# A change to a kernel

A Trainium2 kernel in raw Bass. Each change is traced through the code before it is run; then its result is given, and at the end why.

## The inputs

From the reference program:

~~~python
D_MODEL = 2048
BATCH = 1
SEQ = 256
DEPTH = 1
N_BRANCHES = 3
POOL_WINDOWS = (2, 4, 8, 16)
N_POOL_GROUPS = 4
POOL_DIM = D_MODEL // 2
POOL_GROUP_DIM = POOL_DIM // N_POOL_GROUPS
CONV_DIM = D_MODEL // 2
CONV_WIDTH = 3
N_HEADS = 8
HEAD_DIM = 128
N_KV_HEADS = 2
GROUP = N_HEADS // N_KV_HEADS
ATTN_DIM = N_HEADS * HEAD_DIM
IDX_HEADS = 16
IDX_DIM = 64
TOPK_MAX = 256
Q_BLOCK = 128
NUM_BUCKETS = 32
MAX_EXACT = NUM_BUCKETS // 2
MAX_DISTANCE = 128
BRANCH_DIM = D_MODEL // 2
MLP_HIDDEN = 4 * D_MODEL
NORM_EPS = 1e-6
IN_SPLITS = (POOL_DIM, CONV_DIM, CONV_DIM, CONV_DIM, ATTN_DIM, N_KV_HEADS * HEAD_DIM,
             N_KV_HEADS * HEAD_DIM, IDX_HEADS * IDX_DIM, IDX_DIM, IDX_HEADS)
IN_WIDTH = sum(IN_SPLITS)
CTX_LEN = 256
GRID_W = 64
ATT_W = (3 * D_MODEL) // 4
N_Q_HEADS = ATT_W // HEAD_DIM
N_KV_HEADS_2 = 4
Q_PER_KV = N_Q_HEADS // N_KV_HEADS_2
KV_W = N_KV_HEADS_2 * HEAD_DIM
FNET_W = D_MODEL // 4
N_FNET_GROUPS = 4
FNET_GROUP = FNET_W // N_FNET_GROUPS
def setup_inputs(seed=0):
    out = dict(first_inputs(seed))
    for name, value in second_inputs(seed + 1).items():
        if name != "x":
            out[name + "_2"] = value
    return out
def setup_inputs(seed=0):
    import zlib
    import numpy as np
    out = dict(_drawn_inputs(seed))
    spreads = {}
    factors = {'ctx_2': 5.758,
     'b_ada_2': 8.0,
     'norm_g_2': 8.0,
     'q_norm_g_2': 8.0,
     'k_norm_g_2': 8.0,
     'final_g_2': 5.563}
    for name, (base, spread) in spreads.items():
        noise = np.random.default_rng([zlib.crc32(name.encode()), seed]).standard_normal(out[name].shape)
        drawn = base * np.exp(spread * noise) if base else spread * noise
        out[name] = __import__('jax').numpy.asarray(drawn.astype(out[name].dtype))
    for name, factor in factors.items():
        out[name] = (out[name] * factor).astype(out[name].dtype)
    return out
~~~

## The kernel

This version passes the check below. Parts that the changes do not touch are left out, as marked.

~~~python
import math
from collections import defaultdict
from contextlib import ExitStack
import numpy as np
import concourse.bass as bass
from concourse import mybir
from concourse.alu_op_type import AluOpType as ALU
ACT = mybir.ActivationFunctionType
AX = mybir.AxisListType.X
F32 = mybir.dt.float32
F32R = mybir.dt.float32r
D = 2048
EPS = 1e-6
KC = 2
NRAW = 5
# ... lines 16 to 20 left out
TURN_QK = ((6, 7), (5, 7), (5, 7), (5, 7), (5, 4))
# ... lines 22 to 35 left out
    rs = np.tile(np.stack([-si, si], 2).reshape(256, 128), (1, 4))
    rc = rc.reshape(2, 128, 512).transpose(1, 0, 2).reshape(128, 1024)
    rs = rs.reshape(2, 128, 512).transpose(1, 0, 2).reshape(128, 1024)
# ... lines 39 to 56 left out
        self.sem, self.n = sem, 0
    def up(self):
        self.n += 1
        return 1
# ... lines 61 to 105 left out
def program(nc, a, out, scratch_e, scratch_x):
    ctx = ExitStack()
    with ctx:
        ctx.enter_context(nc.allow_low_precision("float32 values are kept in two exact float32r parts"))
        jobs = job_list(a)
        chunks, of, given = [], {}, [0, 0]
        for i, j in enumerate(jobs):
            of[j.name] = j
            j.pair, j.first = i % 2, len(chunks)
# ... lines 115 to 119 left out
        NQ = len(chunks)
# ... lines 121 to 127 stand in the diff
            ada_after[q].append(n)
# ... lines 129 to 131 left out
        for q in range(NQ):
# ... lines 133 to 136 left out
        pe_at, act_at, dve_at = defaultdict(list), defaultdict(list), defaultdict(list)
        def side(table, q, part, *arg):
# ... lines 139 to 146 stand in the diff
            side(act_at, u - 2, "turn_x", u)
            side(dve_at, u - 2, "turn_x", u)
        side(pe_at, 7, "bias_row")
        side(dve_at, 8, "bias_row")
        units = [(1, par, i) for i in range(4) for par in range(2)] + [(0, par, i) for i in range(2) for par in range(2)]
        for u in range(12):
            q = of["vw"].end + 1 + 4 * (u // 2)
            if u % 2 == 0:
                side(pe_at, q, "index_dots", u)
            side(act_at, q + 1, "index_relu", u)
            side(dve_at, q + 1 + 2 * (u % 2), "index_sum", u)
        for tt in range(2):
# ... lines 159 to 187 left out
        for tt in range(2):
            side(dve_at, of["wo3"].end + tt, "x1_add", tt)
        for tt in range(2):
# ... lines 191 to 204 left out
        for s, q0, n in ((1, of["wo0"].first + 9, 1), (2, of["kc"].first + 6, 2), (3, of["vc"].first + 7, 2)):
# ... lines 206 to 255 left out
        raw = [sb(f"raw{i}", [128, KC, 512]) for i in range(NRAW)]
# ... lines 257 to 267 left out
        whi, wlo = split_buffers("whi", 64), split_buffers("wlo", 192)
        op0_at = line(64)
        op0h, op0l = sb("op0h", [128, 16, 256], F32R), sb("op0l", [128, 16, 256], F32R)
# ... lines 271 to 273 left out
        tmp = [sb(f"tmp{i}", [128, 512]) for i in range(6)]
        ident = sb("ident", [128, 128])
        vat = sb("vat", [128, 112])
        vbt = sb("vbt", [128, 114])
        csil = sb("csil", [128, 32])
        abt = sb("abt", [128, 32, 2])
# ... lines 280 to 285 stand in the diff
        stat = sb("stat", [128, 420])
# ... lines 287 to 289 left out
        def bg(name, shape, kb, dt=F32):
            return at(name, shape, big + int(kb * 1024), dt)
# ... lines 292 to 295 left out
        wi = bg("wi", [128, 2, 16], 13)
# ... lines 297 to 301 left out
        mk = bg("mk", [128, 2, 256], 26)
# ... lines 303 to 309 stand in the diff
        yah, yal = bg("yah", [128, 8, 256], 52, F32R), bg("yal", [128, 8, 256], 60, F32R)
        cm = bg("cm", [128, 2, 256], 68)
        oneh = bg("oneh", [128, 384], 70)
        vst = bg("vst", [128, 128], 71.5)
# ... lines 314 to 347 left out
        lo_of = {"x0": op0l, "x1": op0l, "x2": op0l, "pool": op1l, "conv": op1l, "mix": op1l, "hid0": op1l, "hid1": op1l, "hid2": op1l,
# ... lines 349 to 351 left out
        def col(name, n=2):
            if name not in columns:
                columns[name] = used[0]
                used[0] += n
                assert used[0] <= 420
            return stat[:, columns[name]:columns[name] + n]
# ... lines 358 to 363 stand in the diff
            return ctx.enter_context(nc.semaphore("s_" + name))
        s_raw = [sem(f"raw{i}") for i in range(NRAW)]
        s_hi, s_lo, s_pe = sem("chunk_high"), sem("chunk_low"), sem("chunk_done")
        s_pair = [sem("pair0_read"), sem("pair1_read")]
        s_ada, s_adam, s_adav, s_a5 = sem("ada_block"), [sem("gate_summed0"), sem("gate_summed1")], sem("gate_added"), sem("gate_bias")
        s_adaq, s_adaf = sem("ada_quarters"), sem("ada_folded")
# ... lines 370 to 382 stand in the diff
        s_v1 = sem("v1")
        s_winr, s_pwm, s_psc, s_phi, s_plo = sem("pool_window"), sem("pool_weight"), sem("pool_scaled"), sem("pool_high"), sem("pool_operand")
        s_cy, s_chi, s_clo = sem("conv_taps"), sem("conv_high"), sem("conv_operand")
# ... lines 386 to 408 left out
        norms = [("x0", 0), ("x0", 1), ("ctx", 0), ("ctx", 1), ("mixed", 0), ("mixed", 1), ("x1", 0), ("x1", 1), ("kc", 0), ("kc", 1),
                 ("mlp", 0), ("mlp", 1), ("x2", 0), ("x2", 1), ("k", 0), ("k", 1), ("qq0", 0), ("qq0", 1), ("qq1", 0), ("qq1", 1),
                 ("qq2", 0), ("qq2", 1), ("x3", 0), ("x3", 1)]
        norm_no = {v: i + 1 for i, v in enumerate(norms)}
        QK = ("kc", "k", "qq0", "qq1", "qq2")
        SILU = ("za0", "za1", "zb", "za2")
        ROWS = ("x0", "ctx", "x1", "x2")
        def norm_col(name, tt):
            w = 4 if name in QK else 1
            c = col(f"n_{name}{tt}", 2 * w)
            return c[:, 0:w], c[:, w:2 * w]
# ... lines 420 to 434 stand in the diff
                                         ("c_2", 16, "l (r c) -> (l r) c"), ("c_ctx_2", 16, "(r c) -> r c")):
                        sp.dma_start(vsu[r0:r0 + n, :], a[name] if pat is None else a[name].rearrange(pat, c=128)).then_inc(s_vb, 16)
                        r0 += n
                    sp.dma_start(vsu[82:114, :], a["b_ada_2"][:, 0:4096].rearrange("l (r c) -> (l r) c", c=128)).then_inc(s_vb, 16)
                if i >= NRAW:
                    was, mm = loads[i - NRAW]
                    if was == "w":
                        sp.wait_ge(s_lo, mm + 1)
                    else:
                        sp.wait_ge(s_ada, mm + 1)
# ... lines 445 to 468 left out
        def _(pool):
            def rstd(name, tt):
                r = norm_no[name, tt]
                dst = norm_col(name, tt)[1]
                pool.wait_ge(s_var, r)
                pool.tensor_tensor(dst, dst, mhalf[:, 0:dst.shape[-1]], ALU.pow).then_inc(s_rstd, 1)
            def ada_sum(j):
                g = gbc[:, 512 * (j - 8):512 * (j - 7)]
                pool.wait_ge(s_ada, 8 * j + 8)
                pool.partition_all_reduce(tmp[4 + j % 2][:, :], tmp[4 + j % 2][:, :], 128, bass.bass_isa.ReduceOp.add).then_inc(s_adam[j % 2], 1)
                pool.wait_ge(s_a5, 32)
                pool.wait_ge(s_adam[j % 2], 1 + (j - 8) // 2)
                pool.tensor_tensor(g, g, tmp[4 + j % 2][:, :], ALU.add).then_inc(s_adav, 1)
# ... lines 482 to 484 left out
            def totals2(i):
                pool.wait_ge(s_sum2, 2 * i + 2)
# ... lines 487 to 494 stand in the diff
            pool.dma_start(gqk[:, 0, :], a["q_norm_g_2"].partition_broadcast(128).rearrange("p a n -> p (a n)")).then_inc(s_gqk, 16)
# ... lines 496 to 504 stand in the diff
                           bass.AP(scratch_e.tensor, 8 * SKEW, [[384, 8], [0, 128], [1, 384]])).then_inc(s_skew, 16)
# ... lines 506 to 509 left out
            pool.dma_start(g1b[:, :], a["norm_gains"][0, 1:2, :].partition_broadcast(128).rearrange("p a n -> p (a n)")).then_inc(s_g1b, 16)
            for i in range(4):
                t, c = i // 2, 1024 * (i % 2)
                pool.wait_ge(s_pe, of["g20"].first + 8 + 6 * i)
# ... lines 514 to 570 left out
            for i in range(4):
                t, c = i // 2, 1024 * (i % 2)
                pool.wait_ge(s_pe, of["pa0"].first + 4 * i)
# ... lines 574 to 576 left out
            pool.wait_ge(s_pe, of["pa3"].end)
            pool.dma_start(fgb[:, :], a["final_g_2"].partition_broadcast(128)).then_inc(s_fgb, 16)
            ada_sum(11)
            rstd("x3", 0)
# ... lines 581 to 599 stand in the diff
                    turn_x0(u)
                    return
                src = (None, ctxs, macc, macc)[s]
                ps = bank[4 + u % 4]
                if kp == 0:
                    pe.wait_ge(s_rows, 2 * s)
                if kp >= 4:
                    pe.wait_ge(s_turned, u - 11)
                elif kp == 0 and s == 1:
                    pe.wait_ge(s_ya, 8)
                    pe.wait_ge(s_acol, 1)
                elif s == 2:
                    pe.wait_ge(s_turned, u - 11)
                elif kp == 0 and s == 3:
                    pe.wait_ge(s_qkr, 2)
                for i in range(4):
# ... lines 616 to 622 stand in the diff
                pe.wait_ge(s_oneh, 16)
                pe.wait_ge(s_relb, 16)
                pe.wait_ge(s_oper, 8)
                pe.matmul(bank[4][0:8, 0:384], a5[0:32, 0:8], oneh[0:32, :], start=True, stop=True).then_inc(s_erow, 1)
            def ada_fold():
                pe.wait_ge(s_adaq, 16)
                pe.matmul(bank[6][:, 0:256], foldm[:, :], quart[:, :, :, :], start=True, stop=True).then_inc(s_adaf, 1)
            def index_dots(u):
# ... lines 631 to 639 left out
                for j in range(nh):
                    for par in range(2):
                        lo = 64 * par
                        mm = pe.matmul(bank[4 + par][:, j * nk:(j + 1) * nk], qb[lo:lo + 64, nh * i + j, 128 * tt:128 * tt + 128],
# ... lines 644 to 646 left out
            def pool_weight(g):
# ... lines 648 to 652 left out
                for dt in range(2):
                    for ct in range(2):
                        mm = pe.matmul(bank[7][:, 256 * dt:256 * dt + 256], pw[:, g, ct, 128 * dt:128 * dt + 128],
# ... lines 656 to 697 left out
            def scores2(h):
# ... lines 699 to 711 left out
                for st in range(4):
                    keys, ps = slice(128 * (st % 2), 128 * (st % 2) + 128), bank[4 + 2 * e + st // 2][:, 256 * (st % 2):256 * (st % 2) + 256]
# ... lines 714 to 716 left out
                    mm = pe.matmul(ps, kl[:, kv, keys], qh, start=False, stop=True)
                mm.then_inc(s_sc2, 1)
            def values2(h):
# ... lines 720 to 723 left out
                for st in range(4):
                    vv = vx if st < 2 else vc
                    mm = pe.matmul(bank[4][:, 256 * e:256 * e + 256], vv[:, st % 2, 128 * kv:128 * kv + 128], keyed[e][:, st, :],
                                   start=st == 0, stop=st == 3)
                mm.then_inc(s_av2, 1)
            def fourier_t(g):
# ... lines 730 to 735 left out
                for tt in range(2):
                    mm = pe.matmul(bank[6][:, 256 * tt:256 * tt + 256], ub[:, tt, 128 * g:128 * g + 128], cst[:, tt, :], start=True, stop=True)
                mm.then_inc(s_ft, 1)
            def fourier_d(g):
# ... lines 740 to 742 left out
                for i in range(2):
# ... lines 744 to 750 stand in the diff
                if job.x in ("x0", "ctx", "x1", "x2"):
                    pe.wait_ge(s_oper, 8 * ("x0", "ctx", "x1", "x2").index(job.x) + k // 2 + 1)
                elif job.x == "pool":
                    pe.wait_ge(s_plo, k // 2 + 1)
                elif job.x == "conv":
                    pe.wait_ge(s_clo, k // 2 + 1)
                elif job.x == "ya":
                    pe.wait_ge(s_ya, k + 2)
                elif job.x == "mix":
                    pe.wait_ge(s_mix, k // 2 + 1)
                elif job.x == "att":
# ... lines 762 to 768 left out
            def chunk(q, tts=(0, 1), half=None):
# ... lines 770 to 772 left out
                h, l = whi[job.mode][q % NSPL], wlo[job.mode][q % NSPL]
                if k == 0 and job.before:
                    pe.wait_ge(s_pair[job.pair], job.before)
                elif job.name == "qi1" and k == 0:
# ... lines 777 to 782 stand in the diff
                    if q == 0:
                        pe.wait_ge((s_lo0, s_lo)[kk], 1)
                        pe.wait_ge((s_oper0, s_oper)[kk], 1)
                    ka, first, last = job.kt0 + k + kk, k + kk == 0, k + kk == job.nkt - 1
                    if job.mode == "T":
# ... lines 788 to 791 left out
                        for o, tt, c0, c1 in parts_of:
                            rows = slice(tt, 256, 2) if job.name == "ub" else slice(128 * tt, 128 * tt + 128)
# ... lines 794 to 796 left out
                            mm = pe.matmul(o, tl, h[:, kk, c0:c1], start=False, stop=last, skip_group_check=True)
                    else:
                        for m in range(job.n // 128):
                            o = banks[m // 2][:, 256 * (m % 2):256 * (m % 2) + 256]
                            wh, wl = h[:, kk, 128 * m:128 * m + 128], l[:, kk, 128 * m:128 * m + 128]
                            pe.matmul(o, wh, xh[:, ka, :], start=first and m % 2 == 0, stop=False, skip_group_check=True)
                            pe.matmul(o, wh, xl[:, ka, :], start=False, stop=False, skip_group_check=True)
                            mm = pe.matmul(o, wl, xh[:, ka, :], start=False, stop=last, skip_group_check=True)
                if half == 0:
                    if q == NQ - 1:
                        mm.then_inc(s_o2half, 1)
                elif 1 in tts:
                    mm.then_inc(s_pe, 1)
                elif q == NQ - 1:
                    mm.then_inc(s_o2first, 1)
            def warm(n):
# ... lines 813 to 827 stand in the diff
                    parts[name](*arg)
                chunk(q)
            for q in range(NQ - NSPL, NQ):
                chunk(q, (0,))
            for half in range(2):
                for q in range(NQ - NSPL, NQ):
# ... lines 834 to 839 stand in the diff
                act.wait_ge(s_raw[i], v)
                if q >= NSPL:
                    act.wait_ge(s_pe, q - NSPL + 1)
                act.activation(whi[job.mode][q % NSPL][:, :, 0:job.n], raw[i][:, :, 0:job.n], ACT.Copy).then_inc(s_hi, 1)
            def square(src, junk, name, tt):
                act.activation(junk, src[:, tt, :], ACT.Square, accum_out=norm_col(name, tt)[0]).then_inc(s_sumsq, 1)
            def ctx_square(tt):
                act.wait_ge(s_ctxin[tt], 32)
                if tt:
                    act.wait_ge(s_sumsq, 3)
                square(ctxs, ctxj[:, :], "ctx", tt)
            def x1_square(tt):
                act.wait_ge(s_x1, tt + 1)
                square(X, macc[:, tt, :], "x1", tt)
# ... lines 854 to 863 stand in the diff
                    turn_x0(u)
                    return
                ps, tm = bank[4 + u % 4], tmp[2 + u % 2]
                act.wait_ge(s_turn, u - 7)
                if kp >= 2:
                    act.wait_ge(s_oper, u - 1)
                if u == 8:
                    act.wait_ge(s_acol, 1)
                elif u == 24:
                    act.wait_ge(s_dnsq, 8)
                for j in range(2):
                    kt = 2 * kp + j
                    scale = (None, acol[:, kt, 1:2], vat[:, 32 + kt:33 + kt], acol[:, kt, 0:1])[s]
                    bias = (0.0, abt[:, kt, 1:2], 0.0, abt[:, kt, 0:1])[s]
                    i = act.activation(tm[:, 256 * j:256 * j + 256], ps[:, 256 * j:256 * j + 256], ACT.Identity, bias=bias, scale=scale)
                i.then_inc(s_turned, 1)
            def vectors_b():
                act.wait_ge(s_vbt, 1)
                act.activation(csil[:, :], vbt[:, 50:82], ACT.Sigmoid).then_inc(s_csig, 1)
            def index_relu(u):
# ... lines 884 to 887 left out
            def pool_scale(g):
# ... lines 889 to 891 left out
                for dt in range(2):
                    c = 2 * g + dt
                    act.activation(tmp[5][:, 256 * dt:256 * dt + 256], bank[7][:, 256 * dt:256 * dt + 256], ACT.Copy,
                                   scale=vbt[:, c:c + 1]).then_inc(s_psc, 1)
# ... lines 896 to 918 left out
            def turn_qk(s, tt):
                ps = bank[TURN_QK[s][tt]]
# ... lines 921 to 935 left out
            def softmax2_exp(h):
                p = keyed[h % 2]
                act.wait_ge(s_less2, h + 1)
                act.activation(p[:, :, :], p[:, :, :], ACT.Exp, scale=ATT_SCALE).then_inc(s_exp2, 1)
            def values2(h):
                act.wait_ge(s_atv, h + 1)
                act.activation(op1h[:, h, :], keyed[h % 2][:, 0, :], ACT.Copy).then_inc(s_ahi, 1)
            def fourier_t(g):
# ... lines 944 to 948 left out
                act.activation(tmp[4][:, :], bank[6][:, :], ACT.Copy).then_inc(s_ftr, 1)
# ... lines 950 to 956 stand in the diff
            def ep_copy(job, b0, b1):
                c = {"qi0": 0, "qi1": 4, "q0": 0, "q1": 4}[job.name]
                if job.name == "q0":
                    act.wait_ge(s_idx, 12)
                act.activation(qb[:, c:c + 2, :], half(b0), ACT.Copy).then_inc(s_pair[job.pair], 1)
            def ep_kk(job, b0, b1):
                act.activation(kt1[:, :, :], half(b0), ACT.Copy).then_inc(s_pair[job.pair], 1)
                act.activation(kid[:, :], b1[:, 0:256], ACT.Copy).then_inc(s_pair[job.pair], 1)
            def ep_vw(job, b0, b1):
                for tt, b in ((0, b0), (1, b1)):
                    act.activation(v1[:, tt, :], b[:, 0:256], ACT.Copy).then_inc(s_v1, 1)
# ... lines 968 to 1089 left out
            def ep_o2(job, b0, b1):
                c = job.arg
                for tt in range(2):
                    if c == 3 and tt == 1:
                        for i in range(2):
                            act.wait_ge(s_o2v, 8 + i)
                            act.activation(tmp[3][:, 256 * i:256 * i + 256], X2[:, 1, 1536 + 256 * i:1792 + 256 * i], ACT.Square,
                                           accum_out=col("x3_halves")[:, i:i + 1]).then_inc(s_o2sq, 1)
                        break
                    act.wait_ge(s_o2v, 2 * c + tt + 1)
                    act.activation(tmp[2 * (c % 2) + tt][:, :], X2[:, tt, 512 * c:512 * c + 512], ACT.Square,
                                   accum_out=ss_all[:, 2, tt, c:c + 1]).then_inc(s_o2sq, 1)
                if c == 3:
                    act.wait_ge(s_rstd, norm_no["x3", 1])
                    act.wait_ge(s_o2g, 6)
                    x = X2[:, 1, 0:768]
# ... lines 1106 to 1125 stand in the diff
                if q + AHEAD < NQ:
                    high(q + AHEAD)
                if q in ends and ends[q].ep in eps:
                    if q < NQ - 1:
                        act.wait_ge(s_pe, q + 1)
                    eps[ends[q].ep](ends[q], *pair_of(ends[q]))
        @block.vector
# ... lines 1133 to 1139 stand in the diff
                x, h = raw[landed["w", q][0]][:, :, 0:job.n], whi[job.mode][q % NSPL][:, :, 0:job.n]
                v.wait_ge(s_hi, q + 1)
                v.tensor_tensor(wlo[job.mode][q % NSPL][:, :, 0:job.n], x, h.bitcast(F32), ALU.subtract).then_inc(s_lo, 1)
# ... lines 1143 to 1171 left out
            def variance(name, tt, n):
                ss, rs = norm_col(name, tt)
                v.tensor_scalar(rs, ss, 1.0 / n, EPS, ALU.mult, ALU.add).then_inc(s_var, 1)
            def row_var(s, tt):
                v.wait_ge(s_sumsq, 2 * s + tt + 1)
                variance(ROWS[s], tt, D)
            def row_norm(s, tt):
# ... lines 1179 to 1196 stand in the diff
                if u == 8:
                    v.wait_ge(s_pe, of["b23"].end)
                v.wait_ge(s_turned, u - 7)
# ... lines 1200 to 1208 stand in the diff
                    v.tensor_tensor(csil[:, :], csil[:, :], vbt[:, 50:82], ALU.mult).then_inc(s_csil, 1)
                    v.wait_ge(s_csil, 1)
            def bias_row():
                v.wait_ge(s_erow, 1)
                v.tensor_copy(erow[0:8, :], bank[4][0:8, 0:384]).then_inc(s_erow_v, 1)
            def index_sum(u):
                tt, par, i = units[u]
                nh, nk = (2, 256) if tt else (4, 128)
                s, first = sc[:, tt, 0:nk], u in (0, 8)
# ... lines 1218 to 1236 left out
            def top_rounds(tt, r):
# ... lines 1238 to 1412 left out
            def turn_qk(s, tt):
                dst, h0, low = ((ktx, 0, ktxl), (qt, 0, qtl[0]), (qt, 4, qtl[1]), (qt, 8, qtl[2]))[s - 1]
# ... lines 1415 to 1427 left out
            def fourier_d(g):
# ... lines 1429 to 1436 left out
                v.tensor_tensor(tmp[5][:, 0:128], bank[7][:, 0:128], tmp[5][:, 256:384], ALU.add).then_inc(own.sem, own.up())
                v.tensor_tensor(tmp[5][:, 128:256], bank[7][:, 0:128], tmp[5][:, 256:384], ALU.subtract).then_inc(own.sem, own.up())
                v.wait_ge(own.sem, own.n)
# ... lines 1440 to 1446 stand in the diff
                     "softmax2_share": softmax2_share, "values2": values2, "fourier_d": fourier_d}
            def ep_copy(job, b0, b1):
                c = {"qi0": 2, "qi1": 6, "q0": 2, "q1": 6}[job.name]
                if job.name == "q0":
                    v.wait_ge(s_idx, 12)
                v.tensor_copy(qb[:, c:c + 2, :], half(b1)).then_inc(s_pair[job.pair], 1)
# ... lines 1453 to 1459 stand in the diff
                    v.memset(cz[:, :, 0:2], 0.0)
# ... lines 1461 to 1598 left out
            def ep_o2_last(job, b0, b1):
                v.wait_ge(s_adav, 4)
                tm, x, y = tmp[2], X2[:, 0, 1536:2048], tmp[0]
                pre, rs = norm_col("x3", 0)
# ... lines 1603 to 1625 left out
                ss = col("x3_halves")
                pre, rs = norm_col("x3", 1)
                v.wait_ge(s_o2sq, 8)
                v.tensor_scalar(pre, ss[:, 0:1], pre, None, ALU.add).then_inc(own.sem, own.up())
                v.wait_ge(own.sem, own.n)
                v.wait_ge(s_pe, job.end)
                columns(1)
                v.wait_ge(s_o2sq, 9)
                v.tensor_scalar(rs, ss[:, 1:2], pre, 1.0 / D, ALU.add, ALU.mult).then_inc(s_var, 1)
                v.wait_ge(s_rstd, norm_no["x3", 1])
                v.wait_ge(s_o2g, 9)
                v.tensor_scalar(X2[:, 1, 1536:2048], tmp[1][:, :], rs, None, ALU.mult).then_inc(s_fin, 1)
# ... lines 1638 to 1673 stand in the diff
                if q + AHEAD < NQ:
                    low(q + AHEAD)
                    for i in ada_after[q + AHEAD]:
                        ada(i)
                if q == NQ - 1:
                    ep_o2_last(ends[q], *pair_of(ends[q]))
                elif q in ends and ends[q].ep in eps:
                    v.wait_ge(s_pe, q + 1)
                    eps[ends[q].ep](ends[q], *pair_of(ends[q]))
_INS = ["x", "norm_gains", "w_in", "pool_w", "pool_scale", "conv_w", "rel_bias", "w_branch", "w_gate", "b_gate",
# ... lines 1684 to 1701 left out
~~~

## The check

Each version is built for the chip and then run in the instruction-level simulator with its race detector on. The run must end, and the outputs must be finite and agree with the reference within bounds. A version can fail by a data race, a semaphore race, a deadlock, NaN or inf, wrong values, a read of memory that it has not written, or a refusal by the build. The simulator fills memory that was never written with NaN and refuses most reads of bytes that still belong to an earlier tile. The race detector takes semaphore waits and drains, with what follows from them, as order. Queue order serves between TensorE's matmuls and transposes, except in the row-tile case below; on another engine it does not order a compute instruction's write after an earlier compute instruction's read, whatever the distance. It also counts as data races, when nothing orders them, two engines on one PSUM bank and 32-partition quadrant, reads included; two matmuls from different row tiles of one tiling mode into one bank and quadrant; and two Pool instructions in which different Q7 cores both read or both write the same 16 partitions, the cores being counted from each operand's start partition. A wait on an engine's compute instruction covers its earlier compute instructions. Most reads of SBUF or PSUM bytes last written under another tensor's name are refused, padding included.

## Change 1, to the kernel above

~~~diff
--- before.py
+++ after.py
@@ -121,7 +121,7 @@
         ends = {j.end - 1: j for j in jobs}
         ada_after = defaultdict(list)
         n = 0
-        for q in (list(range(of["qi1"].first + 2, of["vw"].first, 3)) + list(range(of["pool0"].first, NQ, 3)))[:13] + list(range(of["q0"].first + 2, NQ, 3))[:51]:
+        for q in (list(range(of["pool0"].first, of["cc0"].first, 3)) + list(range(of["cb0"].first, of["q0"].first, 5)))[:13] + list(range(of["q0"].first + 2, NQ, 3))[:51]:
             ada_after[q].append(n)
             n += 1
         for q in list(range(of["ga1"].first + 3, NQ, 3))[:31] + [of["ga1"].first + 99]:
@@ -139,8 +139,18 @@
             table[q].append((part, arg))
         side(pe_at, 5, "vectors_b")
         side(dve_at, 6, "vectors_b", 0)
-        side(act_at, 6, "vectors_b")
-        side(dve_at, 7, "vectors_b", 1)
+        side(act_at, 23, "vectors_b")
+        side(dve_at, 24, "vectors_b", 1)
+        for tt in range(2):
+            side(act_at, 8 + tt, "x0_square", tt)
+            side(dve_at, 8 + tt, "x0_var", tt)
+        side(dve_at, 10, "x0_diagonal")
+        side(pe_at, 11, "x0_spread")
+        side(dve_at, 11, "x0_spread")
+        for p, q in enumerate((12, 13, 14, 16, 17, 18, 20, 21)):
+            side(dve_at, q, "x0_norm", p)
+            side(act_at, q, "x0_high", p)
+            side(dve_at, q + 1, "x0_low", p)
         for u in range(2, 8):
             side(pe_at, u - 1, "turn_x", u)
         for u in range(3, 8):
@@ -280,6 +290,7 @@
         acol = sb("acol", [128, 16, 2])
         quad = sb("quad", [128, 4])
         a5 = tmp[5]
+        spread, diagonal, ones = tmp[4][:, 0:256], tmp[4][:, 256:512], tmp[5][:, 128:256]
         gqk = sb("gqk", [128, 2, 128])
         mhalf = sb("mhalf", [128, 4])
         recip = sb("recip", [128, 16])
@@ -303,7 +314,8 @@
         mx = bg("mx", [128, 16, 256], 28)
         cu = bg("cu", [128, 4, 256], 32)
         pw = bg("pw", [128, 4, 2, 256], 36)
-        junk0 = bg("junk0", [128, 2048], 36)
+        junk0 = bg("junk0", [128, 2048], 14)
+        x0t = bg("x0t", [128, 16, 256], 24)
         cz = bg("cz", [128, 4, 258], 44)
         gt = [bg(f"gt{i}", [128, 4, 256], 44 + 4 * i) for i in range(2)]
         x0 = bg("x0", [128, 2, 2048], 52)
@@ -358,6 +370,10 @@
         bank = [ctx.enter_context(nc.psum_tensor(f"ps{i}", [128, 512], F32)) for i in range(8)]
         def pair_of(job):
             return bank[2 * job.pair], bank[2 * job.pair + 1]
+        def turned_x0(u, j):
+            if u == 0:
+                return bank[4 + j][:, 0:256]
+            return bank[4 + (u + 1) % 4][:, 256 * j:256 * j + 256]
         def half(ps):
             return ps[:, :].rearrange("p (k t) -> p k t", k=2)
         def sem(name):
@@ -370,13 +386,16 @@
         s_acol = sem("ada_columns")
         s_dve = sem("dve_step")
         s_const = sem("pool_constants")
-        s_x = [sem(f"x_rows{i}") for i in range(2)]
-        s_va, s_vb, s_ident = sem("vectors_a"), sem("vectors_b"), sem("ident")
+        s_x = [sem(f"x_columns{i}") for i in range(4)]
+        s_va, s_vg, s_vb, s_ident = sem("vectors_a"), sem("gate_vectors"), sem("vectors_b"), sem("ident")
         s_vst, s_vat, s_vsu, s_vbt, s_csig, s_csil = sem("va_turned"), sem("vat"), sem("vb_turned"), sem("vbt"), sem("c_sigmoid"), sem("c_silu")
         s_cm, s_gqk, s_oneh, s_relb, s_pm, s_pw = sem("cm"), sem("gqk"), sem("oneh"), sem("rel_bias"), sem("recip"), sem("pw")
         s_sumsq, s_var, s_rstd, s_rows = sem("row_squares"), sem("variance"), sem("rstd"), sem("rows_normed")
-        s_x0n, s_x0a, s_o2first = sem("x0_rows_normed"), sem("x0_rows_scaled"), sem("o2_first_rows")
-        s_zero, s_turn0, s_x0hi, s_oper0, s_lo0 = sem("zeros"), sem("x_turned_first"), sem("x0_high"), sem("x_operand_first"), sem("chunk_low_first")
+        s_o2first = sem("o2_first_rows")
+        s_zero, s_turn0, s_x0s, s_x0hi, s_oper0, s_lo0 = (
+            sem("zeros"), sem("x0_turned"), sem("x0_gained"), sem("x0_high"), sem("x_operand_first"), sem("chunk_low_first"))
+        s_ones, s_diag, s_spread, s_rb = sem("ones"), sem("x0_diagonal"), sem("x0_spread"), sem("x0_spread_read")
+        s_xn, s_xnhi, s_xnop, s_hi0, s_table = sem("x0_normed"), sem("x0_normed_high"), sem("x0_operand"), sem("chunk_high_first"), sem("table_loaded")
         s_turn, s_turned, s_oper = sem("x_turned"), sem("x_scaled"), sem("x_operand")
         s_skew, s_erow, s_erow_v, s_erow_w, s_bt = sem("bias_copies"), sem("bias_row"), sem("bias_row_read"), sem("bias_row_stored"), sem("bias_table")
         s_idx, s_idxr, s_idxs, s_mk = sem("index_dots"), sem("index_relu"), sem("index_sum"), sem("mask")
@@ -420,15 +439,10 @@
         block = ctx.enter_context(nc.Block())
         @block.sync
         def _(sp):
-            def rows_of(x, tt):
-                return a[x][0, 128 * tt:128 * tt + 128, :]
-            for t in range(2):
-                sp.dma_start(x0[:, t, :], rows_of("x", t)).then_inc(s_x[t], 16)
             sp.dma_start(ident[:, :], a["k_ident"]).then_inc(s_ident, 16)
-            sp.dma_start(vst[0:64, :], a["norm_gains"].rearrange("l g (r c) -> (l g r) c", c=128)).then_inc(s_va, 16)
-            sp.dma_start(vst[64:112, :], a["b_gate"].rearrange("l g (r c) -> (l g r) c", c=128)).then_inc(s_va, 16)
             for i, (kind, m) in enumerate(loads):
                 if i == 4:
+                    sp.dma_start(vst[64:112, :], a["b_gate"].rearrange("l g (r c) -> (l g r) c", c=128)).then_inc(s_vg, 16)
                     r0 = 0
                     for name, n, pat in (("pool_scale", 8, "l (r c) -> (l r) c"), ("conv_w", 24, "l k (r c) -> (l k r) c"),
                                          ("norm_g_2", 16, "l (r c) -> (l r) c"), ("q_norm_g_2", 1, None), ("k_norm_g_2", 1, None),
@@ -487,8 +501,6 @@
                 pool.partition_all_reduce(total[:, :, :], total[:, :, :], 128, bass.bass_isa.ReduceOp.add).then_inc(s_total2, 1)
             pool.memset(mhalf[:, :], -0.5).then_inc(s_const, 1)
             pool.wait_ge(s_const, 1)
-            rstd("x0", 0)
-            rstd("x0", 1)
             pool.wait_ge(s_raw[0], 16)
             pool.dma_start(oneh[0:32, :], a["k_onehot"]).then_inc(s_oneh, 16)
             pool.dma_start(cm[:, :, :], a["k_cm"].rearrange("p (t s) -> p t s", t=2)).then_inc(s_cm, 16)
@@ -496,9 +508,12 @@
             pool.dma_start(gqk[:, 1, :], a["k_norm_g_2"].partition_broadcast(128).rearrange("p a n -> p (a n)")).then_inc(s_gqk, 16)
             pool.dma_start(recip[:, :], a["k_recip"]).then_inc(s_pm, 16)
             pool.dma_start(a5[0:32, 0:8], a["rel_bias"]).then_inc(s_relb, 16)
-            pool.dma_start(pw[:, :, :, :], a["pool_w"].rearrange("l g (c p) d -> p (l g) c d", p=128)).then_inc(s_pw, 16)
             pool.wait_ge(s_erow_v, 1)
             pool.dma_start(bass.AP(scratch_e.tensor, 8 * SKEW, [[384, 8], [1, 384]]), erow[0:8, :]).then_inc(s_erow_w, 16)
+            rstd("x0", 0)
+            rstd("x0", 1)
+            pool.wait_ge(s_xnop, 8)
+            pool.dma_start(pw[:, :, :, :], a["pool_w"].rearrange("l g (c p) d -> p (l g) c d", p=128)).then_inc(s_pw, 16)
             pool.wait_ge(s_pe, of["pool1"].first)
             pool.wait_ge(s_erow_w, 16)
             pool.dma_start(bass.AP(scratch_e.tensor, 0, [[SKEW, 8], [513, 128], [1, 384]]),
@@ -581,19 +596,16 @@
             rstd("x3", 1)
         @block.tensor
         def _(pe):
+            def turn_x0_part(kt, ps):
+                for tt in range(2):
+                    mm = pe.transpose(ps[:, 128 * tt:128 * tt + 128], x0[:, tt, 128 * kt:128 * kt + 128], ident[:, :])
+                mm.then_inc(s_turn0, 1)
             def turn_x0(u):
-                if u == 1:
-                    pe.wait_ge(s_vat, 1)
-                if u in (2, 3):
-                    pe.wait_ge(s_x0a, 1)
-                else:
-                    pe.wait_ge(s_x0n, (3, 4, 0, 0, 6, 6, 6, 6)[u])
-                if u >= 2:
-                    pe.wait_ge(s_oper, u - 1)
-                for kt in (2 * u, 2 * u + 1):
-                    for tt in range(2):
-                        mm = pe.transpose(bank[4 + kt % 4][:, 128 * tt:128 * tt + 128], x0[:, tt, 128 * kt:128 * kt + 128], ident[:, :])
-                    mm.then_inc(s_turn0, 1)
+                pe.wait_ge(s_x[u // 2], 16)
+                if u >= 3:
+                    pe.wait_ge(s_x0s, 2 if u < 5 else u - 2)
+                for j in range(2):
+                    turn_x0_part(2 * u + j, turned_x0(u, j))
             def turn_x(u):
                 s, kp = u // 8, u % 8
                 if s == 0:
@@ -616,7 +628,14 @@
                     kt, tt = 2 * kp + i // 2, i % 2
                     mm = pe.transpose(ps[:, 128 * i:128 * i + 128], src[:, tt, 128 * kt:128 * kt + 128], ident[:, :])
                 mm.then_inc(s_turn, 1)
+            def x0_spread():
+                pe.wait_ge(s_ones, 1)
+                pe.wait_ge(s_diag, 1)
+                pe.wait_ge(s_oper, 8)
+                pe.matmul(bank[6][:, 0:256], ones, diagonal, start=True, stop=True).then_inc(s_spread, 1)
             def vectors_b():
+                pe.wait_ge(s_vg, 16)
+                pe.transpose(bank[3][:, 256:304], vst[64:112, :], ident[64:112, 64:112])
                 pe.wait_ge(s_vb, 128)
                 pe.transpose(bank[3][:, 128:242], vsu[0:114, :], ident[0:114, 0:114]).then_inc(s_vsu, 1)
             def bias_row():
@@ -744,7 +763,7 @@
                     x = tmp[4][:, :].rearrange("p (e c t) -> p e c t", e=2, c=2)[:, :, i, :]
                     mm = pe.matmul(bank[7][:, 0:256], cdt[:, i, :], x, start=i == 0, stop=i == 1)
                 mm.then_inc(s_fd, 1)
-            parts = {"turn_x": turn_x, "vectors_b": vectors_b, "bias_row": bias_row, "ada_fold": ada_fold, "index_dots": index_dots, "pool_weight": pool_weight,
+            parts = {"turn_x": turn_x, "x0_spread": x0_spread, "vectors_b": vectors_b, "bias_row": bias_row, "ada_fold": ada_fold, "index_dots": index_dots, "pool_weight": pool_weight,
                      "scores1": scores1, "turn1": turn1, "values1": values1, "turn_x": turn_x,
                      "turn_qk": turn_qk, "scores2": scores2, "values2": values2, "fourier_t": fourier_t, "fourier_d": fourier_d}
             def operand_wait(job, k):
@@ -777,6 +796,8 @@
                     pe.wait_ge(s_vbt, 1)
                 if job.fresh and q:
                     operand_wait(job, k)
+                elif job.name == "kk":
+                    pe.wait_ge(s_xnop, k // 2 + 1)
                 if q:
                     pe.wait_ge(s_lo, q + 1)
                 for kk in range(KC):
@@ -813,15 +834,14 @@
                 for i in range(n):
                     pe.matmul(bank[3][:, 0:256], tmp[0][:, 0:128], tmp[0][:, 0:256], start=True, stop=True)
             pe.wait_ge(s_zero, 1)
-            warm(12)
+            warm(7)
             pe.wait_ge(s_ident, 16)
-            pe.wait_ge(s_va, 32)
-            pe.transpose(bank[7][:, 0:112], vst[0:112, :], ident[0:112, 0:112]).then_inc(s_vst, 1)
-            warm(4)
+            pe.wait_ge(s_va, 16)
+            pe.transpose(bank[2][:, 0:64], vst[0:64, :], ident[0:64, 0:64]).then_inc(s_vst, 1)
             turn_x(0)
-            warm(1)
+            warm(2)
             turn_x(1)
-            warm(1)
+            warm(2)
             assert not any(pe_at[q] for q in range(NQ - NSPL, NQ))
             for q in range(NQ - NSPL):
                 for name, arg in pe_at[q]:
@@ -834,6 +854,26 @@
                     chunk(q, (1,), half)
         @block.scalar
         def _(act):
+            x_columns = a["x"][0].rearrange("(t p) c -> p t c", p=128)
+            def columns_of_x(j):
+                act.dma_start(x0[:, :, 512 * j:512 * j + 512], x_columns[:, :, 512 * j:512 * j + 512]).then_inc(s_x[j], 16)
+            columns_of_x(0)
+            act.dma_start(vst[0:64, :], a["norm_gains"].rearrange("l g (r c) -> (l g r) c", c=128)).then_inc(s_va, 16)
+            for j in range(1, 4):
+                columns_of_x(j)
+            def high_first(kk):
+                act.wait_ge(s_raw[0], 16)
+                act.activation(whi["W"][0][:, kk, :], raw[0][:, kk, :], ACT.Copy).then_inc((s_hi0, s_hi)[kk], 1)
+            def x0_square(tt):
+                if tt:
+                    act.wait_ge(s_sumsq, 1)
+                for j in range(2):
+                    act.wait_ge(s_x[j], 16)
+                act.activation(junk0[:, 0:1024], x0[:, tt, 0:1024], ACT.Square, accum_out=col("x0_parts")[:, tt:tt + 1]).then_inc(s_sumsq, 1)
+            def x0_high(p):
+                act.wait_ge(s_pe, of["qi1"].first + p + 1)
+                act.wait_ge(s_xn, p + 1)
+                act.activation(op0h[:, 2 * p:2 * p + 2, :], x0t[:, 2 * p:2 * p + 2, :], ACT.Copy).then_inc(s_xnhi, 1)
             def high(q):
                 job, k = chunks[q]
                 i, v = landed["w", q]
@@ -854,10 +894,13 @@
             def x2_square(tt):
                 act.wait_ge(s_x2, tt + 1)
                 square(X, macc[:, tt, :], "x2", tt)
+            def turn_x0_part(u, j):
+                kt = 2 * u + j
+                act.wait_ge(s_turn0, kt + 1)
+                return act.activation(x0t[:, kt, :], turned_x0(u, j), ACT.Identity, scale=vat[:, kt:kt + 1])
             def turn_x0(u):
-                for kt in (2 * u, 2 * u + 1):
-                    act.wait_ge(s_turn0, kt + 1)
-                    act.activation(op0h[:, kt, :], bank[4 + kt % 4][:, 0:256], ACT.Identity, scale=vat[:, kt:kt + 1]).then_inc(s_x0hi, 1)
+                turn_x0_part(u, 0)
+                turn_x0_part(u, 1).then_inc(s_x0s, 1)
             def turn_x(u):
                 s, kp = u // 8, u % 8
                 if s == 0:
@@ -950,7 +993,7 @@
             def fourier_d(g):
                 act.wait_ge(s_fv, g + 1)
                 act.activation(op1h[:, 12 + g, :], tmp[5][:, 0:256], ACT.Copy).then_inc(s_fhi, 1)
-            parts = {"vectors_b": vectors_b, "ctx_square": ctx_square, "x1_square": x1_square, "x2_square": x2_square, "turn_x": turn_x, "index_relu": index_relu,
+            parts = {"x0_square": x0_square, "x0_high": x0_high, "vectors_b": vectors_b, "ctx_square": ctx_square, "x1_square": x1_square, "x2_square": x2_square, "turn_x": turn_x, "index_relu": index_relu,
                      "pool_scale": pool_scale, "softmax1_exp": softmax1_exp,
                      "turn1": turn1, "values1": values1, "scale_qk": scale_qk, "turn_qk": turn_qk, "scores2": scores2, "softmax2_exp": softmax2_exp,
                      "values2": values2, "fourier_t": fourier_t, "fourier_d": fourier_d, "split_kc": split_kc}
@@ -1106,20 +1149,16 @@
                     act.activation(x, x, ACT.Copy, scale=norm_col("x3", 1)[1]).then_inc(s_fina, 1)
             eps = {"copy": ep_copy, "kk": ep_kk, "vw": ep_vw, "pool": ep_pool, "cu": ep_cu, "cb": ep_cb, "gate": ep_gate, "br": ep_br,
                    "wo": ep_wo, "up": ep_up, "dn": ep_dn, "qk": ep_qk, "v": ep_v, "silu": ep_silu, "gate2": ep_gate2, "pa": ep_pa, "o2": ep_o2}
-            for t in range(2):
-                act.wait_ge(s_x[t], 16)
-                if t:
-                    act.wait_ge(s_sumsq, 1)
-                act.activation(junk0[:, 0:1024], x0[:, t, 0:1024], ACT.Square, accum_out=col("x0_parts")[:, t:t + 1]).then_inc(s_sumsq, 1)
-            for i in range(3):
+            act.wait_ge(s_zero, 1)
+            act.activation(col("table"), tmp[0][:, 0:2], ACT.Identity).then_inc(s_table, 1)
+            act.wait_ge(s_vat, 1)
+            turn_x0_part(0, 0).then_inc(s_x0s, 1)
+            high_first(0)
+            turn_x0_part(0, 1).then_inc(s_x0s, 1)
+            high_first(1)
+            for i in range(1, 3):
+                turn_x(i)
                 high(i)
-                if i == 0:
-                    act.wait_ge(s_vat, 1)
-                turn_x(i)
-                if i == 1:
-                    act.wait_ge(s_rstd, 2)
-                    x = x0[:, 1, 512:1024]
-                    act.activation(x, x, ACT.Copy, scale=norm_col("x0", 1)[1]).then_inc(s_x0a, 1)
             for q in range(NQ):
                 for name, arg in act_at[q]:
                     parts[name](*arg)
@@ -1133,7 +1172,7 @@
         def _(v):
             own = Steps(s_dve)
             def low_first(kk):
-                v.wait_ge(s_hi, 1)
+                v.wait_ge((s_hi0, s_hi)[kk], 1)
                 v.tensor_tensor(wlo["W"][0][:, kk, :], raw[0][:, kk, :], whi["W"][0][:, kk, :].bitcast(F32), ALU.subtract).then_inc((s_lo0, s_lo)[kk], 1)
             def low(q):
                 job = chunks[q][0]
@@ -1179,18 +1218,15 @@
                 src, dst = ((x0, x0), (ctxs, ctxs), (X, macc), (X, macc))[s]
                 v.wait_ge(s_rstd, norm_no[ROWS[s], tt])
                 v.tensor_scalar(dst[:, tt, :], src[:, tt, :], norm_col(ROWS[s], tt)[1], None, ALU.mult).then_inc(s_rows, 1)
-            def low_x0(u, j):
-                k = 2 * u + j
-                v.wait_ge(s_x0hi, k + 1)
-                i = v.scalar_tensor_tensor(op0l[:, k, :], bank[4 + k % 4][:, 0:256], vat[:, k:k + 1], op0h[:, k, :].bitcast(F32), ALU.mult, ALU.subtract)
-                if j:
-                    i.then_inc(s_oper, 1)
-                elif u == 0:
-                    i.then_inc(s_oper0, 1)
+            def split_x0(u, j, n):
+                k = slice(2 * u + j, 2 * u + j + n)
+                v.wait_ge(s_x0s, u + j + 1 if u == 0 else u + 2)
+                v.tensor_copy(op0h[:, k, :], x0t[:, k, :]).then_inc(s_x0hi, 1)
+                v.wait_ge(s_x0hi, u + j + 1 if u == 0 else u + 2)
+                return v.tensor_tensor(op0l[:, k, :], x0t[:, k, :], op0h[:, k, :].bitcast(F32), ALU.subtract)
             def turn_x(u):
                 if u < 8:
-                    low_x0(u, 0)
-                    low_x0(u, 1)
+                    split_x0(u, 0, 2).then_inc(s_oper, 1)
                     return
                 s, k = u // 8, 2 * (u % 8)
                 h, l, x = (op0h, hch)[s == 1][:, k:k + 2, :], (op0l, hcl)[s == 1][:, k:k + 2, :], half(tmp[2 + u % 2])
@@ -1200,9 +1236,34 @@
                 v.tensor_copy(h, x).then_inc(own.sem, own.up())
                 v.wait_ge(own.sem, own.n)
                 v.tensor_tensor(l, x, h.bitcast(F32), ALU.subtract).then_inc(s_oper, 1)
+            def x0_var(tt):
+                part, (ss, rs), x = col("x0_parts")[:, tt:tt + 1], norm_col("x0", tt), x0[:, tt, 1024:2048]
+                for j in (2, 3):
+                    v.wait_ge(s_x[j], 16)
+                v.tensor_tensor_reduce(junk0[:, 1024:2048], x, x, 1.0, D * EPS, ALU.mult, ALU.add, ss).then_inc(own.sem, own.up())
+                v.wait_ge(own.sem, own.n)
+                v.wait_ge(s_sumsq, tt + 1)
+                v.tensor_scalar(rs, part, ss, 1.0 / D, ALU.add, ALU.mult).then_inc(s_var, 1)
+            def x0_diagonal():
+                v.wait_ge(s_rstd, 2)
+                for tt in range(2):
+                    op = v.tensor_scalar(diagonal[:, 128 * tt:128 * tt + 128], ident[:, :], norm_col("x0", tt)[1], None, ALU.mult)
+                op.then_inc(s_diag, 1)
+            def x0_spread():
+                v.wait_ge(s_spread, 1)
+                v.tensor_copy(spread, bank[6][:, 0:256]).then_inc(s_rb, 1)
+                v.wait_ge(s_rb, 1)
+            def x0_norm(p):
+                x = x0t[:, 2 * p:2 * p + 2, :]
+                v.tensor_tensor(x, x, spread.unsqueeze(1).broadcast_to([128, 2, 256]), ALU.mult).then_inc(s_xn, 1)
+            def x0_low(p):
+                k = slice(2 * p, 2 * p + 2)
+                v.wait_ge(s_xnhi, p + 1)
+                v.tensor_tensor(op0l[:, k, :], x0t[:, k, :], op0h[:, k, :].bitcast(F32), ALU.subtract).then_inc(s_xnop, 1)
             def vectors_b(step):
                 if step == 0:
                     v.wait_ge(s_vsu, 1)
+                    v.tensor_copy(vat[:, 64:112], bank[3][:, 256:304])
                     v.tensor_copy(vbt[:, :], bank[3][:, 128:242]).then_inc(s_vbt, 1)
                 else:
                     v.wait_ge(s_csig, 1)
@@ -1440,7 +1501,7 @@
                 v.tensor_tensor(tmp[5][:, 0:256], tmp[5][:, 0:256], zs[:, 12 + g, :], ALU.mult).then_inc(s_fv, 1)
                 v.wait_ge(s_fhi, g + 1)
                 v.tensor_tensor(op1l[:, 12 + g, :], tmp[5][:, 0:256], op1h[:, 12 + g, :].bitcast(F32), ALU.subtract).then_inc(s_four, 1)
-            parts = {"vectors_b": vectors_b, "bias_row": bias_row, "index_sum": index_sum, "top_rounds": top_rounds, "pool_window": pool_window, "pool_low": pool_low, "conv_taps": conv_taps,
+            parts = {"x0_var": x0_var, "x0_diagonal": x0_diagonal, "x0_spread": x0_spread, "x0_norm": x0_norm, "x0_low": x0_low, "vectors_b": vectors_b, "bias_row": bias_row, "index_sum": index_sum, "top_rounds": top_rounds, "pool_window": pool_window, "pool_low": pool_low, "conv_taps": conv_taps,
                      "softmax1_max": softmax1_max, "softmax1_scale": softmax1_scale, "values1": values1, "fold_map": fold_map, "ada_quarters": ada_quarters,
                      "ada_columns": ada_columns, "row_var": row_var, "row_norm": row_norm, "turn_x": turn_x, "x1_add": x1_add, "mlp_add": mlp_add,
                      "turn_qk": turn_qk, "split_kc": split_kc, "rotate": rotate, "softmax2_max": softmax2_max, "softmax2_less": softmax2_less, "softmax2_sum": softmax2_sum,
@@ -1453,7 +1514,7 @@
             def ep_vw(job, b0, b1):
                 for tt, b in ((0, b0), (1, b1)):
                     v.wait_ge(s_v1, tt + 1)
-                    v.tensor_scalar(wi[:, tt, :], b[:, 256:272], 0.25, None, ALU.mult).then_inc(s_pair[job.pair], 1)
+                    v.tensor_scalar(wi[:, tt, :], b[:, 256:272], norm_col("x0", tt)[1], 0.25, ALU.mult, ALU.mult).then_inc(s_pair[job.pair], 1)
             def ep_cc(job, b0, b1):
                 was = of[f"cu{job.arg}"]
                 if job.arg == 0:
@@ -1638,36 +1699,17 @@
                 v.tensor_scalar(X2[:, 1, 768:1536], X2[:, 1, 768:1536], rs, None, ALU.mult).then_inc(s_fin, 1)
             eps = {"copy": ep_copy, "vw": ep_vw, "cc": ep_cc, "cb": ep_cb, "br": ep_br, "wo": ep_wo, "up": ep_up, "dn": ep_dn, "qk": ep_qk,
                    "silu": ep_silu, "pb": ep_pb, "pa": ep_pa, "o2": ep_o2}
-            def x0_var(tt):
-                part, (ss, rs), x = col("x0_parts")[:, tt:tt + 1], norm_col("x0", tt), x0[:, tt, 1024:2048]
-                v.wait_ge(s_x[tt], 16)
-                v.tensor_tensor_reduce(junk0[:, 1024:2048], x, x, 1.0, D * EPS, ALU.mult, ALU.add, ss).then_inc(own.sem, own.up())
-                v.wait_ge(own.sem, own.n)
-                v.wait_ge(s_sumsq, tt + 1)
-                v.tensor_scalar(rs, part, ss, 1.0 / D, ALU.add, ALU.mult).then_inc(s_var, 1)
-            def x0_norm(tt, c0, c1):
-                x = x0[:, tt, c0:c1]
-                v.wait_ge(s_rstd, tt + 1)
-                v.tensor_scalar(x, x, norm_col("x0", tt)[1], None, ALU.mult).then_inc(s_x0n, 1)
             v.memset(tmp[0][:, 0:256], 0.0).then_inc(s_zero, 1)
-            x0_var(0)
-            x0_norm(0, 0, 512)
-            x0_var(1)
-            x0_norm(0, 512, 1024)
+            v.memset(ones, 1.0).then_inc(s_ones, 1)
             v.wait_ge(s_vst, 1)
-            v.tensor_copy(vat[:, :], bank[7][:, 0:112]).then_inc(s_vat, 1)
-            x0_norm(1, 0, 256)
+            v.tensor_copy(vat[:, 0:64], bank[2][:, 0:64]).then_inc(s_vat, 1)
+            split_x0(0, 0, 1).then_inc(s_oper0, 1)
             low_first(0)
-            x0_norm(1, 256, 512)
-            low_x0(0, 0)
+            split_x0(0, 1, 1).then_inc(s_oper, 1)
             low_first(1)
-            low_x0(0, 1)
-            low(1)
-            turn_x(1)
-            low(2)
-            turn_x(2)
-            x0_norm(0, 1024, 2048)
-            x0_norm(1, 1024, 2048)
+            for i in range(1, 3):
+                turn_x(i)
+                low(i)
             for q in range(NQ):
                 for name, arg in dve_at[q]:
                     parts[name](*arg)
~~~

### Trace

1. Hunks in order.
- `ada_after`: the first 13 slots move to pool0..cc0 and cb0..q0.
- Side tables: `vectors_b` moves; x0_square/var/diagonal/spread/norm/high/low are added.
- `spread`, `diagonal` sit in tmp[4], `ones` in tmp[5][:,128:256].
- `junk0` moves to 14 KiB, new `x0t` [128,16,256] at 24 KiB.
- `turned_x0` maps transposes to banks 4..7.
- New semaphores: s_x (four), s_vg, s_x0s, s_ones, s_diag, s_spread, s_rb, s_xn, s_xnhi, s_xnop, s_hi0, s_table.
- sync: x rows and gains leave; b_gate moves to i == 4.
- Pool: rstd x0 after the erow store, pw load after s_xnop 8.
- PE: turn_x0, x0_spread, a second transpose in vectors_b, the kk wait, the prologue.
- ACT: x and gain DMAs, high_first, x0_square, x0_high, turn_x0_part, the prologue.
- DVE: split_x0, x0_var, x0_diagonal, x0_spread, x0_norm, x0_low, wi scaling, the prologue.

2. Arithmetic. The qi jobs use an unnormalised operand, while kk waits on `s_xnop` and vw runs after that. Relu commutes with a positive row factor, and `wi` is multiplied by `norm_col("x0", tt)[1]`, which restores the query row's rstd. The spread matmul gives sum_k ones[k,m]*diagonal[k,n] = rstd[n] on every partition, in the token order of x0t. The values hold.

3. ada count. Job order is left out. The old list gave 13 + 51; the new one gives 13 if the ranges are long enough. With three jobs of 8 chunks at stride 3 (8 items) and four at stride 5 (7 items), the total is 15, cut to 13. The deciding list is unseen; nothing printed shows a shortage.

4. Overlay space. junk0 is 8 KiB, 14..22. x0t is 16 KiB, 24..40. x0 is 52..68. pw at 36..44 overlaps x0t, and its DMA now follows `pool.wait_ge(s_xnop, 8)`, after the last x0t read by x0_low(7). That closes pw. cm, oneh and vst lie at 68 KiB and above, clear of x0.

5. Does x0_norm overwrite x0t while split_x0 still reads it, both on DVE? Queue order does not order a write after a read. DVE x0_spread waits `s_spread`, and the PE matmul behind it waited `s_oper` 8. s_oper rises once for (0,1) and once for each of u=1..7, so 8 covers every split. Ordered.

6. x0_high(p) overwrites op0h[2p,2p+1] after `s_pe >= qi1.first+p+1`, which means qi1 chunk p is done. x0_low follows s_xnhi p+1 and so inherits that. PE kk chunk k waits s_xnop k//2+1, where k is the kt index: chunk 0 waits 1, the last (k=14) waits 8. Sound.

7. Deadlock around q=7..12. Pool's rstd sits behind `s_erow_v`, given by DVE bias_row at q=8; PE bias_row at 7 needs s_oper 8, given by the DVE split at q=5. x0_var(0) and (1) are at DVE 8 and 9, and x0_diagonal at 10 waits s_rstd 2. PE at 11 waits s_diag. ACT at q=12 waits s_pe 9 at p=0. No cycle.

8. Counts in split_x0. s_x0s is 1 and 2 for u=0, then u+2. DVE waits 1, 2, 3 (u=1) and 9 (u=7): equal. s_x0hi is counted likewise. s_hi0 and s_hi come from high_first(0) and (1), so chunk 0 adds only one to s_hi, and high(1) makes it 2. Matches `low`.

9. PSUM reuse by PE turn_x0. Banks: u=0 → 4 and 5; u=1 → 6; u=2 → 7; u=3 → 4; u=4 → 5; u=5 → 6; u=6 → 7; u=7 → 4. Waits for u=3 and 4 are s_x0s 2, for u=5 it is 3 (u=1 read), for 6 it is 4, for 7 it is 5 (u=3 read). Reuse between units is ordered.

10. Within a unit, can ACT read one half of a bank while PE writes the other? For u=0 the two parts go to separate banks, bank[4+j]. For u=1, `turned_x0` returns `bank[4 + (u + 1) % 4][:, 256 * j:256 * j + 256]`: kt=2 is bank[6][:,0:256] and kt=3 is bank[6][:,256:512], all 128 partitions. PE runs turn_x0_part(2) and then turn_x0_part(3) with nothing between, and each ends in `mm.then_inc(s_turn0, 1)`, so s_turn0 is 3 after kt=2 and 4 after kt=3. ACT turn_x0_part(1,0) does `act.wait_ge(s_turn0, kt + 1)` = 3, then reads bank[6][:,0:256]. Nothing makes that read wait for s_turn0 4, and nothing makes PE's kt=3 transposes wait for the read.

11. Could another wait order them? Before turn_x(1), ACT waits s_zero, s_vat, s_turn0 1 and 2, s_x0s through its own data only, and s_raw[0]; none comes from PE's kt=3. PE's turn_x0(1) waits only s_x[0] 16, already met for u=0. The page on PSUM in the Trainium skill states that a TensorE write and a ScalarE read collide on one bank and quadrant even at disjoint columns, so the separate halves do not help. The same pattern recurs at u=2 (bank 7, kt 4 and 5) through u=7 (bank 4, kt 14 and 15). The old code put kt in bank 4+kt%4, so neighbouring transposes never shared a bank. This is a race.

12. Other PSUM places. The gain transpose uses bank[2][:,0:64], read by DVE into vat. qi1's first chunk waits s_vbt 1, which covers the earlier vat copy on DVE. In vectors_b two transposes go to bank 3, one with K=48 from partition 64 and one with K=114 from partition 0. These differ in row-tile size, so they are not row tiles of one mode. DVE reads both after s_vsu, and a wait covers earlier PE work. x0_spread writes bank 6 after s_oper 8, past u=5's read. Bias_row in bank 4 also waits s_oper 8, past u=7's read.

13. First reads. `ones` waits s_ones, and a5's load touches columns 0:8 only. col("table") adds two stat columns; how many are in use is left out. The table activation reads tmp[0][:,0:2] after s_zero. New operands are SBUF or PSUM on ACT, DVE and PE, with fp32 matmul operands, all legal as printed.

14. Weighing. Values, counts and reuse hold. The fault met first is in the prologue at u=1: the ScalarE read of bank 6, columns 0:256, against the TensorE transposes into bank 6, columns 256:512, unordered on every schedule and repeated up to u=7. The forecast is a data race on a PSUM bank. Residual doubt is whether the detector needs actual overlap in time, since ACT may lag behind PE at u=1.

Verdict before the run: it fails with a data race (chance of passing: 13 in 100).

### Result

The version failed with a data race.

~~~text
PsumBankConflict: PSUM bank conflict (core 0): Activation READ(ps6) and the earlier PE WRITE(ps6) both use PSUM bank 6, partitions 0-31, and nothing orders them: the earlier instruction is PE instruction #18 and engine Activation is only synchronized with PE instructions through #16.
Prior Instruction I-2123 :  PE Matmult out=[dt.float32@ps6_set+384:[[512, 128], [1, 128]]] in=[dt.float32@ident_80_set:[[128, 128], [1, 128]], dt.float32@x0_113_set+2432:[[4096, 128], [1, 128]]] start_tensor_calc=True stop_tensor_calc=True is_transpose=True tile_size=(128, 128) tile_position=(0, 0)  update:S[s_x0_turned]++1
Current Instruction I-19031 : ACT Activation wait:S[s_x0_turned]>=3 out=[dt.float32@x0t_109_set+512:[[4096, 128], [1, 256]]] in=[dt.float32@ps6_set:[[512, 128], [1, 256]], 0, dt.float32@vat_81_set+2:[[112, 128], [1, 1]], 0] func=ActivationFunctionType.Identity 
~~~

## Trying a fix

Steps 10 and 11 found it. PE instruction #18 writes ps6 from 384 (kt 3); the Activation reads ps6 from 0 at `s_x0_turned` 3, covering only #16. The reader must await the pair's second increment for u of 1 to 7.

~~~diff
--- before.py
+++ after.py
@@ -897,5 +897,5 @@
             def turn_x0_part(u, j):
                 kt = 2 * u + j
-                act.wait_ge(s_turn0, kt + 1)
+                act.wait_ge(s_turn0, kt + 1 if u == 0 else 2 * u + 2)
                 return act.activation(x0t[:, kt, :], turned_x0(u, j), ACT.Identity, scale=vat[:, kt:kt + 1])
             def turn_x0(u):
~~~

For u of 1 to 7 both reads now follow `s_turn0` at 2u + 2, after the whole bank is written, and PE's reuse still waits for `s_x0s`. PE issues both halves with no wait between them, so no deadlock enters; unit 0 keeps its separate banks. The remaining risk is a hidden fault in left-out lines: the moved `junk0` and `x0t` overlays, the `ada_after` count, or `stat` columns. Chance of passing: 82 in 100.

The patched version passed the check.

The run confirms that the wait for 2u + 2 closes the race and that no other fault shows in this check; the patched version was not run on a chip. It cures the fault and gives up only ACT's read of the first half while PE fills the second. "The reader must await" is too strong: separate banks in `turned_x0`, or a PE wait for that read, would also serve. The new overlays and the b_gate move were not tested alone.

## Why change 1 failed

The deciding rule is in the Trainium skill's page on PSUM: two engines on one bank and quadrant collide even at disjoint columns. Before the change, `bank[4 + kt % 4]` kept neighbouring kts in different banks. The page reports `PSUM_COLLISION`, status 1004 and mostly wrong data for the reader, so a chip run can be harmed when the accesses overlap (not run).

The trace in hindsight. The forecast was right, and for the real cause. One slip lies in step 11: "s_x0s through its own data only" is listed among ACT's waits, but ACT only increments `s_x0s` in the printed prologue and does not wait on it. The deciding counts of steps 5, 8 and 9 hold on recount: `s_oper` 8, `s_x0s` 2, 3, 4, 5 for reuse, and 9 for the split at u = 7. The message settles the doubt whether actual overlap in time is needed: it objects that "nothing orders them". Step 3 rested on a guessed job order, and step 13 left the stat column total open. Step 4 settled only `pw`: `mk` at 26 KiB, `mx` at 28 and `cu` at 32 also lie over `x0t`, and the order of their writes rests on lines left out. The patched version shows no failure from any of these under the check.

To carry over. When a change packs two separately signalled PE outputs into halves of one PSUM bank, check that another engine's read of one half and the PE write of the other half are ordered, by a wait on either side, since the hazard is per bank and quadrant and not per column.
